# A change to a kernel

A Trainium2 kernel in Tile. Each change is traced through the code before it is run; then its result is given, and at the end why.

## The inputs

From the reference program:

~~~python
D_MODEL = 1024
BATCH = 1
SEQ = 512
DEPTH = 2
N_MIXERS = 2
N_A = (DEPTH + 1) // 2
N_B = DEPTH // 2
D_RNN = D_MODEL
LRU_BLOCKS = 16
LRU_BW = D_RNN // LRU_BLOCKS
LRU_CONV = 4
LRU_C = 8.0
RWKV_N = 64
RWKV_H = D_MODEL // RWKV_N
R_DECAY = 64
R_AAA = 64
R_GATE = 160
GN_EPS = 64e-5
D_FF = 3 * D_MODEL
FFN_CONV = 3
RMS_EPS = 1e-6
kernel_name = 'hybrid_rglru_rwkv7_convffn'
_drawn_inputs = setup_inputs
def setup_inputs(seed: int = 0) -> dict:
    key = jax.random.key(seed)
    ks = iter(jax.random.split(key, 48))
    f32 = jnp.float32
    nrm = lambda shape, scale: jax.random.normal(next(ks), shape, f32) * scale
    uni = lambda shape, lo, hi: jax.random.uniform(next(ks), shape, f32, lo, hi)
    d = D_MODEL
    u_a = uni((N_A, D_RNN), 0.9, 0.999)
    a_init = u_a ** (1.0 / LRU_C)
    return {
        'x': nrm((BATCH, SEQ, d), 1.0),
        'lru_norm': 1.0 + nrm((N_A, d), 0.02),
        'lru_w_in': nrm((N_A, d, 2 * D_RNN), d ** -0.5),
        'lru_b_in': nrm((N_A, 2 * D_RNN), 0.01),
        'lru_conv_w': nrm((N_A, LRU_CONV, D_RNN), LRU_CONV ** -0.5),
        'lru_conv_b': nrm((N_A, D_RNN), 0.01),
        'lru_gate_w': nrm((N_A, 2, LRU_BLOCKS, LRU_BW, LRU_BW), LRU_BW ** -0.5),
        'lru_gate_b': nrm((N_A, 2, LRU_BLOCKS, LRU_BW), 0.01),
        'lru_lambda': jnp.log(a_init) - jnp.log1p(-a_init),
        'lru_w_out': nrm((N_A, D_RNN, d), D_RNN ** -0.5),
        'lru_b_out': nrm((N_A, d), 0.01),
        'rwkv_norm': 1.0 + nrm((N_B, d), 0.02),
        'rwkv_mix': uni((N_B, 6, d), 0.0, 1.0),
        'rwkv_w_rkv': nrm((N_B, 3, d, d), d ** -0.5),
        'rwkv_w0': uni((N_B, d), -5.0, -1.0),
        'rwkv_w1': nrm((N_B, d, R_DECAY), d ** -0.5),
        'rwkv_w2': nrm((N_B, R_DECAY, d), 0.1 * R_DECAY ** -0.5),
        'rwkv_a0': nrm((N_B, d), 0.1),
        'rwkv_a1': nrm((N_B, d, R_AAA), d ** -0.5),
        'rwkv_a2': nrm((N_B, R_AAA, d), 0.1 * R_AAA ** -0.5),
        'rwkv_g1': nrm((N_B, d, R_GATE), d ** -0.5),
        'rwkv_g2': nrm((N_B, R_GATE, d), R_GATE ** -0.5),
        'rwkv_k_k': 0.85 + nrm((N_B, d), 0.05),
        'rwkv_k_a': 1.0 + nrm((N_B, d), 0.05),
        'rwkv_r_k': nrm((N_B, RWKV_H, RWKV_N), 0.1),
        'rwkv_ln_w': 1.0 + nrm((N_B, d), 0.02),
        'rwkv_ln_b': nrm((N_B, d), 0.01),
        'rwkv_w_out': nrm((N_B, d, d), d ** -0.5),
        'ffn_norm': 1.0 + nrm((DEPTH, d), 0.02),
        'ffn_w_up': nrm((DEPTH, d, 2 * D_FF), d ** -0.5),
        'ffn_conv_w': nrm((DEPTH, FFN_CONV, D_FF), FFN_CONV ** -0.5),
        'ffn_conv_b': nrm((DEPTH, D_FF), 0.01),
        'ffn_w_down': nrm((DEPTH, D_FF, d), D_FF ** -0.5),
        'final_norm': 1.0 + nrm((d,), 0.02),
    }
def setup_inputs(seed=0):
    import zlib
    import numpy as np
    out = dict(_drawn_inputs(seed))
    spreads = {}
    factors = {'lru_norm': 3.71,
     'lru_gate_b': 8.0,
     'lru_b_out': 16.467,
     'rwkv_norm': 3.418,
     'rwkv_w1': 8.0,
     'rwkv_w2': 8.0,
     'rwkv_a0': 2.97,
     'rwkv_a1': 3.14,
     'rwkv_a2': 3.123,
     'rwkv_k_k': 3.48,
     'rwkv_ln_w': 50.344,
     'rwkv_ln_b': 64.0,
     'ffn_conv_b': 28.751,
     'final_norm': 8.036,
     'ffn_norm': 8.0}
    for name, (base, spread) in spreads.items():
        noise = np.random.default_rng([zlib.crc32(name.encode()), seed]).standard_normal(out[name].shape)
        drawn = base * np.exp(spread * noise) if base else spread * noise
        out[name] = __import__('jax').numpy.asarray(drawn.astype(out[name].dtype))
    for name, factor in factors.items():
        out[name] = (out[name] * factor).astype(out[name].dtype)
    return out
~~~

## The kernel

This version passes the check below. Parts that the changes do not touch are left out, as marked.

~~~python
from contextlib import ExitStack
import concourse.bass as bass
import concourse.tile as tile
from concourse import mybir
from concourse.masks import make_identity
F32 = mybir.dt.float32
F32R = mybir.dt.float32r
AF = mybir.ActivationFunctionType
ALU = mybir.AluOpType
AX = mybir.AxisListType
PSUM = bass.MemoryType.PSUM
DRAM = bass.MemoryType.DRAM
NOSYNC = mybir.DependencyInfo(mybir.DependencyClass.NoSync, mybir.DependencyReason.DATA)
P = 128
D = 1024
T = 512
KB = D // P
DFF = 3072
FB = DFF // P
C = 64
NC = T // C
EPS = 1e-6
GN_EPS = 64e-5
DECAY_C = 0.6065306597126334
N4 = 21
WARM = 17
HALVES = (3, 5, 7, 9, 11)
PARAMS = [
    [("lru_b_in", 16), ("lru_conv_w", 32), ("lru_conv_b", 8),
     ("lru_gate_b", 16), ("lru_lambda", 8), ("lru_b_out", 8),
     ("rwkv_norm", 8), ("rwkv_w0", 8), ("rwkv_a0", 8), ("rwkv_k_k", 8), ("lru_norm", 8)],
    [("rwkv_mix", 48), ("rwkv_k_a", 8), ("rwkv_r_k", 8), ("rwkv_ln_w", 8),
# ... lines 33 to 37 left out
    def full(name, lead, groups):
        for g in groups:
            for k in range(0, 8, 2):
                yield name, lead, k * P, g * 512, 2
# ... lines 42 to 59 left out
class Kernel:
    def __init__(self, ctx, tc, I, out):
        self.ctx, self.tc, self.nc, self.I, self.out = ctx, tc, tc.nc, I, out
    def mm3(self, ps, w, x, start, stop, more=False):
        wh, wl = w
        xh, xl = x
        mm = lambda *a, **kw: self.nc.tensor.matmul(ps, *a, skip_group_check=more, **kw)
        mm(wh, xh, start=start, stop=False)
        mm(wh, xl, start=False, stop=False)
        mm(wl, xh, start=False, stop=stop)
    def push(self, task, lane=0):
        self.tasks[lane].append(task)
    def background(self, n, lane=0):
        tasks = self.tasks[lane]
        self.due[lane] += n
        while self.due[lane] >= 1:
            self.due[lane] -= 1
            while tasks and next(tasks[0], None) is None:
                tasks.pop(0)
    def need(self, what):
        while what not in self.done:
            self.background(1)
    def drain(self):
        for lane, tasks in enumerate(self.tasks):
            while tasks:
                self.background(1, lane)
        self.due = [0, 0, 0]
    def bank(self, name="ps"):
        return self.psum.tile([P, 512], F32, tag="bank", name=name, bufs=8)
    def b4(self, dt, shape, name):
        return self.xsp.tile([P] + list(shape), dt, tag="b4", name=name, bufs=N4)
    def pair(self, name):
        t = self.b4(F32R, (2, T), name)
        return t[:, 0], t[:, 1]
    def split(self, src, hi, lo, dve=False, pin=False):
        put = (self.nc.vector.tensor_copy if dve else self.nc.scalar.copy)(hi, src)
        if pin:
            self.tc.keep_in_program_order(put)
        self.pin(put)
        self.pin(self.nc.vector.tensor_tensor(lo, src, hi.bitcast(F32), ALU.subtract))
    def pin(self, ins):
        return self.tc.keep_in_program_order(ins) if self.starting else ins
    def plan_weights(self):
        I = self.I
# ... lines 104 to 106 left out
        def piece(w, r0, c0, k):
            return I["weights"][index[w + (r0, c0, k)]].rearrange("p (k c) -> p k c", k=k)
        def add(w, r0, c0, k=2):
            plan.append((piece(w, r0, c0, k), k, False, None))
        def full(w, groups, rows=8):
            for g in groups:
                for k in range(0, rows, 2):
                    add(w, k * P, g * 512)
        def ffn(l):
            up, dn = ("ffn_w_up", (l,)), ("ffn_w_down", (l,))
            def gu(six):
                for n in range(2 * six, 2 * six + 2):
                    self.quads.append(len(plan))
                    a = lambda i, j: piece(up, j * 512, (1 - i) * DFF + n * 256, 4)
                    if n in HALVES:
                        for first, more in (((0, 0), None), ((1, 1), (1, 0)), ((0, 1), None), ((1, 0), (0, 0)), ((1, 1), None)):
                            plan.append((a(*first), 4, True, more and a(*more)))
                    else:
                        for i, j in ((1, 0), (0, 0), (1, 1), (0, 1)):
                            plan.append((a(i, j), 4, False, None))
                self.quads.append(len(plan))
            def dd(row, n):
                for g in range(2):
                    for k in range(0, n, 2):
                        add(dn, row + k * P, g * 512)
# ... lines 132 to 152 left out
    def weights_load(self, upto):
        while self.n_load < min(upto, len(self.plan)):
# ... lines 155 to 159 left out
            else:
                for j in range(k):
                    self.nc.sync.dma_start(raw[:, j], src[:, j])
                    if j == 0:
                        self.nc.sync.dma_start(self.pv[:, 0:P], self.I["params"][:, 0:P])
            if more is not None:
                self.nc.gpsimd.dma_start(raw, more, accum_op=ALU.add)
            self.loaded[i] = raw
            self.n_load += 1
    def weights_split(self, upto, pin=False, between=None):
        while self.n_split < min(upto, len(self.plan)):
            i = self.n_split
# ... lines 172 to 179 left out
            for j in range(k) if i == 0 else [slice(0, k)]:
                self.split(raw[:, j], hi[:, j], lo[:, j], dve=i == 0 and j == 0, pin=pin)
                if j == 0:
                    between()
            self.splitted[i] = (hi, lo)
            self.n_split += 1
    def next_weights(self, ahead=2):
        while self.plan[self.n_used][2]:
            self.n_used += 1
        i = self.n_used
        self.weights_load(i + 3)
        self.weights_split(i + ahead)
        self.n_used += 1
        return self.splitted.pop(i)
    def project_gen(self, xs, evac, nob=4, kb=8, kc=2, join=2, early=None, x0=0, ahead=2):
        pss = [self.bank(f"acc{o}") for o in range(nob)]
        n = kb // kc
        for cs in [[c] for c in range(n - join)] + [list(range(max(n - join, 0), n))]:
            first = early and cs[0] == 0
            ws = [self.next_weights(1 if first else ahead) for _ in cs]
            if first:
                (wh, wl), = ws
                for part, (w, x) in enumerate(((wh, xs[0][0]), (wl, xs[0][0]), (wh, xs[0][1]))):
                    for o in range(nob):
                        ins = self.nc.tensor.matmul(pss[o], w[:, 0, o * P : (o + 1) * P], x, start=part == 0, stop=False)
                        self.tc.keep_in_program_order(ins)
                early()
                self.weights_split(2, pin=True)
            for o in range(nob):
                for c, (wh, wl) in zip(cs, ws):
                    for k in range(1 if first else 0, kc):
# ... lines 211 to 213 left out
                        if k % 2:
# ... lines 215 to 218 left out
                            yield c + 1 if last else c if half else 0
    def project(self, *args, after=None, rate=2, rate1=0, **kw):
        for c in self.project_gen(*args, **kw):
            self.background(rate)
            self.background(rate1, 1)
            if c and after:
                after(c - 1)
    def setup(self):
        self.tasks, self.due, self.done, self.starting = ([], [], []), [0, 0, 0], set(), True
        nc, tc, ctx = self.nc, self.tc, self.ctx
        self.const = ctx.enter_context(tc.tile_pool(name="const", bufs=1))
        self.psum = ctx.enter_context(tc.tile_pool(name="psum", bufs=1, space=PSUM))
        self.xsp = ctx.enter_context(tc.tile_pool(name="xsp", bufs=1))
        dram = ctx.enter_context(tc.tile_pool(name="dram", bufs=1, space=DRAM))
        self.xd = dram.tile([P, KB, T], F32, name="xd")
        self.tgd = dram.tile([160, T], F32, name="tgd")
        c = self.const
        self.x = c.tile([P, KB, T], F32, tag="x", name="x", bufs=1)
        c.tile([P, 24], F32, name="pad")
        self.ident = c.tile([P, P], F32, name="ident")
        make_identity(nc, self.ident)
        self.inv_d = c.tile([P, 1], F32, name="inv_d")
        nc.vector.memset(self.inv_d, 1.0 / D)
        self.mhalf = c.tile([P, 1], F32, name="mhalf")
        nc.scalar.mul(self.mhalf, self.inv_d, -0.5 * D)
        self.pv = c.tile([P, 4 * P], F32, name="pv")
# ... lines 245 to 250 left out
    def params_rest(self):
        nc = self.nc
        self.om = self.const.tile([P, 48], F32, name="om")
        self.oka = self.const.tile([P, 8], F32, name="oka")
        self.nkk = self.const.tile([P, 8], F32, name="nkk")
        pin = self.tc.keep_in_program_order
        pin(nc.vector.tensor_scalar(self.om, self.vec("rwkv_mix", 0, 48), -1.0, 1.0, ALU.mult, ALU.add))
        pin(nc.vector.tensor_scalar(self.oka, self.vec("rwkv_k_a", 0, 8), -1.0, 1.0, ALU.mult, ALU.add))
        pin(nc.vector.tensor_scalar(self.nkk, self.vec("rwkv_k_k", 0, 8), -1.0, None, ALU.mult))
        yield 1
    def vec(self, name, i, n=1):
        c = self.col[name] + i
        return self.pv[:, c : c + n]
    def norm_begin(self):
        self.sqacc = self.xsp.tile([P, T], F32, tag="sq", name="sqacc", bufs=3)
    def scaled_block(self, cb, gain, room=None):
        nc = self.nc
        xb = self.x[:, cb, :]
        hi, lo = room or self.pair(f"xs{cb}")
        self.pin(nc.scalar.mul(hi, xb, gain))
        self.pin(nc.vector.scalar_tensor_tensor(lo, xb, gain, hi.bitcast(F32), ALU.mult, ALU.subtract))
        return hi, lo
    def norm_block(self, cb, gain, room=None):
        x = self.scaled_block(cb, gain, room)
        self.squares(cb)
        return x
    def squares(self, cb):
        nc, xb = self.nc, self.x[:, cb, :]
        if cb == 0:
            self.pin(nc.scalar.activation(self.sqacc, xb, AF.Square))
        else:
            sq = self.xsp.tile([P, T], F32, tag="sq", name="sq", bufs=3)
            self.pin(nc.scalar.activation(sq, xb, AF.Square))
            self.pin(nc.vector.tensor_tensor(self.sqacc, self.sqacc, sq, ALU.add))
    def norm_end(self, rbs):
        nc = self.nc
        ps = self.bank("ssq")
        for b in range(4):
            nc.tensor.matmul(ps[:, b : b + 1], self.sqacc[:, b * P : (b + 1) * P], self.inv_d, start=True, stop=True)
        ms = self.xsp.tile([P, 4], F32, tag="ms", name="ms", bufs=2)
        self.pin(nc.vector.tensor_scalar(ms, ps[:, :4], EPS, None, ALU.add))
        yield from self.inverse_root(ms, rbs)
    def inverse_root(self, ms, rbs):
        nc = self.nc
        rs = self.rs = self.xsp.tile([P, 4], F32, tag="rs", name="rs", bufs=2)
        nc.gpsimd.tensor_tensor(rs, ms, self.mhalf.to_broadcast([P, 4]), ALU.pow)
        yield 1
        pb = self.bank("rbc")
        for b in range(4):
            nc.tensor.matmul(pb[:, b * P : (b + 1) * P], rs[:, b : b + 1].to_broadcast([P, P]), self.ident, start=True, stop=True)
        rb = self.xsp.tile([P, T], F32, tag="sq", name="rb", bufs=3)
        nc.scalar.copy(rb, pb)
        rbs.append(rb)
        yield 1
# ... lines 305 to 319 left out
        def block(cb):
            xs.append(self.scaled_block(cb, self.vec("lru_norm", cb)))
        return xs, block
    def lru(self):
        nc, tc, I = self.nc, self.tc, self.I
        xs, block = self.load_x()
        with tc.tile_pool(name="lru", bufs=1) as pool:
            def t(tag, bufs, dt=F32, n=T):
                return pool.tile([P, n], dt, tag=tag, name=tag, bufs=bufs)
            self.weights_split(1, between=lambda: block(0))
            def blocks():
                for cb in range(2, KB):
                    block(cb)
                    yield 1
                for cb in range(KB):
                    self.squares(cb)
                    yield 1
                self.done.add("squares")
            pool.tile([P, 56], F32, name="pad")
            gh = pool.tile([P, 8, P], F32R, name="gh")
            gl = pool.tile([P, 8, P], F32R, name="gl")
            nsp, sp, hsp, cb2, nb, gbi = (pool.tile([P, 8], F32, name=n) for n in ("nsp8", "sp8", "hsp8", "cb2", "nb", "gbi"))
            half = lambda e: slice(e * 64, e * 64 + 64)
            inorder = {}
            def behind(name, ins):
                if name in inorder:
                    tc.add_manual_dep(ins.ins, inorder[name].ins.name, NOSYNC, reason="tables")
                return ins
            def gate_weights():
                lam = self.vec("lru_lambda", 0, 8)
                y, s, s2 = (pool.tile([P, 8], F32, name=n) for n in ("spy", "sps", "sps2"))
                self.pin(nc.scalar.activation(y, lam, AF.Abs))
                nc.scalar.activation(y, y, AF.Exp, scale=-1.0)
                nc.vector.tensor_scalar(s, y, 2.0, None, ALU.add)
                nc.vector.reciprocal(s, s)
                nc.vector.tensor_tensor(s, s, y, ALU.mult)
                nc.vector.tensor_tensor(s2, s, s, ALU.mult)
                nc.vector.tensor_scalar(sp, s2, 1.0 / 17, None, ALU.mult)
                yield 1
                for j in range(7, 0, -1):
                    nc.vector.scalar_tensor_tensor(sp, sp, 1.0 / (2 * j + 1), s2, ALU.add, ALU.mult)
                nc.vector.tensor_scalar(sp, sp, 1.0, None, ALU.add)
                yield 1
                nc.vector.tensor_tensor(sp, sp, s, ALU.mult)
                nc.vector.tensor_scalar(sp, sp, 16.0, None, ALU.mult)
                nc.vector.tensor_scalar(s, lam, -8.0, 0.0, ALU.mult, ALU.max)
                nc.vector.tensor_tensor(sp, sp, s, ALU.add)
                nc.vector.tensor_scalar(nsp, sp, -1.0, None, ALU.mult)
                nc.vector.tensor_scalar(hsp, sp, 0.5, None, ALU.mult)
                bu = self.vec("lru_b_in", 8, 8)
                self.pin(nc.vector.tensor_tensor(cb2, self.vec("lru_conv_w", 0, 8), self.vec("lru_conv_w", 8, 8), ALU.add))
                for j in range(2, 4):
                    nc.vector.tensor_tensor(cb2, cb2, self.vec("lru_conv_w", 8 * j, 8), ALU.add)
                nc.vector.tensor_tensor(cb2, cb2, bu, ALU.mult)
                nc.vector.tensor_tensor(cb2, cb2, self.vec("lru_conv_b", 0, 8), ALU.add)
                self.pin(nc.vector.tensor_scalar(nb, bu, -1.0, None, ALU.mult))
                yield 1
                for e in range(2):
                    self.pin(nc.scalar.copy(gbi[half(1 - e)], self.vec("lru_gate_b", 8, 8)[half(e)]))
                yield from self.params_rest()
                self.starting = False
                graw = self.b4(F32, (8, P), "graw")
                nc.sync.dma_start(graw, I["gates"])
                yield 1
                yield 1
                self.split(graw, gh, gl)
                yield 1
            st, us, rbs = {}, {}, []
            root = self.norm_end(rbs)
            held = []
            def taken(o, ps):
                held.append((o, ps))
                if o == 0:
                    self.need("squares")
                    next(root)
                elif o == 2:
                    next(root)
                while rbs and held:
                    take(*held.pop(0))
            def take(b, ps):
                u = us[b] = t("u", 4, n=T + 3)
                nc.vector.tensor_copy(u[:, 0:3], nb[:, b : b + 1].to_broadcast([P, 3]))
                nc.vector.tensor_tensor(u[:, 3:], ps, rbs[0], ALU.mult)
            def gates(b):
                u = us.pop(b)
                xr = t("xr", 3)
                cw = lambda j: self.vec("lru_conv_w", j * 8 + b)
                nc.vector.tensor_scalar(xr, u[:, 0:T], cw(0), cb2[:, b : b + 1], ALU.mult, ALU.add)
                for j in range(1, 4):
                    nc.vector.scalar_tensor_tensor(xr, u[:, j : j + T], cw(j), xr, ALU.mult, ALU.add)
                yield 1
                xh, xl = t("xrs", 4, F32R), t("xrs", 4, F32R)
                self.split(xr, xh, xl)
                yield 1
# ... lines 414 to 429 left out
            def recur(bs):
                for b in bs:
                    inorder["sqrt"] = behind("th", nc.scalar.activation(st[b][2], st[b][2], AF.Sqrt))
                    nc.vector.tensor_tensor(st[b][1], st[b][1], st[b][2], ALU.mult)
                    yield 1
                for b in bs:
                    r, i, th = st[b]
                    last = behind("sqrt", nc.scalar.activation(r, r, AF.Exp, scale=nsp[:, b : b + 1]))
                    nc.vector.scalar_tensor_tensor(i, r, 1.0, i, ALU.add, ALU.mult)
                    nc.vector.tensor_tensor_scan(i, r, i, 0.0, ALU.mult, ALU.add)
                    yield 1
                inorder["exp"] = last
            outs = {}
            yn = {}
            def branch(b, ps):
                yn[b] = t("yn", 4)
                nc.vector.tensor_tensor(yn[b], ps, rbs[0], ALU.mult)
            def gated(bs):
                for b in bs:
                    behind("exp", nc.scalar.activation(yn[b], yn[b], AF.Gelu_apprx_tanh, bias=self.vec("lru_b_in", b)))
                    yield 1
                for b in bs:
                    hs = st[b][1]
                    nc.vector.tensor_tensor(hs, hs, yn[b], ALU.mult)
                    if b % 2:
                        oh, ol = self.pair("out")
                    else:
                        ox = pool.tile([P, 2, T], F32R, tag="out", name="out", bufs=4)
                        oh, ol = ox[:, 0], ox[:, 1]
                    self.split(hs, oh, ol)
                    outs[b] = (oh, ol)
                    yield 1
            self.push(blocks())
            self.push(gate_weights())
            for g in range(2):
                self.project(xs, (lambda o, ps: take(4 + o, ps)) if g else taken, rate=1.2, join=2 if g else 1, early=None if g else lambda: block(1))
                for b in (0, 1, 2, 3) if g == 0 else (4, 5):
                    self.push(gates(b))
            self.push(recur(range(4)))
            for b in (6, 7):
                self.push(gates(b))
            self.push(recur(range(4, 8)))
            for g in range(2):
                self.project(xs, lambda o, ps: branch(g * 4 + o, ps), rate=1.9)
                self.push(gated(range(g * 4, g * 4 + 4)))
            xs2 = {}
            self.norm_begin()
            def fin(b, ps):
                xb = self.x[:, b, :]
                nc.vector.scalar_tensor_tensor(xb, ps, self.vec("lru_b_out", b), xb, ALU.add, ALU.add)
                xs2[b] = self.norm_block(b, self.vec("ffn_norm", b))
            for g in range(2):
                self.project(outs, lambda o, ps: fin(g * 4 + o, ps), rate=1.7)
        return xs2
    def ffn(self, l, xs, finish, after=None):
        nc, tc = self.nc, self.tc
        last = l == 1
        with tc.tile_pool(name=f"ffn{l}", bufs=1) as pool:
            def t(tag, bufs, dt=F32, n=T):
                return pool.tile([P, n], dt, tag=tag, name=tag, bufs=bufs)
            rbs, norm = [], []
            gpads = [pool.tile([P, 2, T + 2], F32, name=f"gpad{i}") for i in range(2)]
            for u in gpads:
                nc.vector.memset(u[:, :, 0:2], 0.0)
            late = []
            xtok = None
            if last:
                xtok = pool.tile([P, 4, D], F32, name="xtok")
            def by_tokens():
                for b in range(4):
                    for h in range(2):
                        ps = self.bank("xtk")
                        for j in range(4):
                            nc.tensor.transpose(ps[:, j * P : (j + 1) * P], self.x[:, h * 4 + j, b * P : (b + 1) * P], self.ident)
                        nc.scalar.copy(xtok[:, b, h * 512 : (h + 1) * 512], ps)
                        yield 1
            def start(c):
                if c == 0:
                    norm.append(self.norm_end(rbs))
                    next(norm[0])
                elif c == 1:
                    next(norm[0])
                    if last:
                        self.push(by_tokens())
            H = T // 2
            two = lambda ps: ps.rearrange("p (e t) -> p e t", e=2)
            sums = [pool.tile([P, 2, 4, H], F32R, tag="xt", name="xt", bufs=4) for _ in range(4)]
            gain = lambda b: self.vec("ffn_norm", l * 8 + b)
            def operands():
                n1, t2, t3, t4 = sums
                def parts(t, k, f):
                    nc.scalar.copy(t[:, 0, k], f)
                    nc.vector.tensor_tensor(t[:, 1, k], f, t[:, 0, k].bitcast(F32), ALU.subtract)
                stt = nc.vector.scalar_tensor_tensor
                minus = pool.tile([P, 4], F32, name="minus")
                nc.vector.tensor_scalar(minus, self.vec("ffn_norm", l * 8 + 4, 4), -1.0, None, ALU.mult)
                for k in range(4):
                    x1, x2 = self.x[:, k, :], self.x[:, 4 + k, :]
# ... lines 528 to 543 left out
            def hidden(n):
                if last and n // 2 % 2:
                    if n == 2:
                        self.drain()
                    if n % 2 == 0:
                        self.xhid = self.const.tile([P, 2, 2, 2, T], F32R, tag="x", name="hid", bufs=1)
                    return self.xhid[:, n % 2]
                if n == 0:
                    pool.tile([P, 16], F32, name="pad")
                return pool.tile([P, 2, 2, T], F32R, tag="hid", name="hid", bufs=2 if last else 4)
            rb = lambda u, v: rbs[0][:, u:v].unsqueeze(1).to_broadcast([P, 2, v - u])
            tt, stt = nc.vector.tensor_tensor, nc.vector.scalar_tensor_tensor
            class Pair:
                def __init__(pair, n):
                    pair.n, pair.gp = n, gpads[n % 2]
                    pair.w, pair.bank, pair.s = {}, {}, {}
                def gate(pair, e):
                    if not e:
                        pair.ge = pool.tile([P, 2, T], F32, tag="ge", name="ge", bufs=2)
                    fb = 2 * pair.n + e
                    cv = t("cv", 2)
                    cw = lambda j: self.vec(f"ffn_conv_w{l}", j * FB + fb)
                    nc.scalar.activation(cv, pair.gp[:, e, 0:T], AF.Identity, bias=self.vec(f"ffn_conv_b{l}", fb), scale=cw(0))
                    for j in range(1, 3):
                        nc.vector.scalar_tensor_tensor(cv, pair.gp[:, e, j : j + T], cw(j), cv, ALU.mult, ALU.add)
                    nc.scalar.activation(pair.ge[:, e], cv, AF.Gelu_apprx_tanh)
                def room(pair):
                    pair.hid = hidden(pair.n)
                    hids.extend((pair.hid[:, e, 0], pair.hid[:, e, 1]) for e in range(2))
            class Whole(Pair):
                order = (("G0", "U0", "G1", "U1"), ())
                def weights(pair, p):
                    pass
# ... lines 577 to 661 left out
            def ahead(j):
                while made[0] < min(j, len(seq)):
                    n, p = seq[made[0]]
                    if n not in pairs:
                        pairs[n] = kind(n)(n)
                    pairs[n].weights(p)
                    made[0] += 1
# ... lines 669 to 684 left out
            def down(n, b0, blocks, between, then):
                final = n == 11
                pieces = blocks // 2
                for g in range(2):
                    if last:
                        pss = [self.bank(f"acc{o}") for o in range(4)]
                        end = final and g == 1
                        for cs in [range(pieces)] if g else [(i,) for i in range(pieces)]:
# ... lines 693 to 695 left out
                            for b in range(4):
                                s = slice(b * P, (b + 1) * P)
                                for m in (slice(0, 256), slice(256, 512)) if end and b == 3 else (slice(0, 512),):
                                    ps = (self.bank("acc4") if m.start else pss[b])[:, m]
                                    for c, (wh, wl) in zip(cs, ws):
                                        for k in range(2):
                                            kk = c * 2 + k
                                            hh, hl = hids[b0 + kk]
                                            nc.tensor.matmul(ps, hh[:, s], wh[:, k, m], start=kk == 0, stop=False)
                                            nc.tensor.matmul(ps, hl[:, s], wh[:, k, m], start=False, stop=False)
                                            nc.tensor.matmul(ps, hh[:, s], wl[:, k, m], start=False, stop=kk == blocks - 1)
                                    if cs[-1] == pieces - 1:
                                        m = slice(g * 512 + m.start, g * 512 + m.stop)
# ... lines 709 to 716 left out
                        def ev(o, ps):
                            b = g * 4 + o
                            xb = self.x[:, b, :]
                            nc.vector.tensor_tensor(xb, xb, ps, ALU.add)
                            if final:
                                finish(b, room)
                        def hook(c):
                            if not g and c == 0:
                                between()
                            elif not g and c == pieces - 1:
                                then()
                        self.project(hids, ev, kb=blocks, join=2 if g else 1, rate=0.5 if final else 2, after=hook, x0=b0)
            rooms = []
            def room(b):
                if b % 2 == 0:
                    rooms.append(pool.tile([P, 2, 2, T], F32R, tag="xt", name="hx", bufs=4))
                return rooms[-1][:, b % 2, 0], rooms[-1][:, b % 2, 1]
            for n in range(3, 12, 2):
                products((n, 7))
                if n == 11 and not last:
                    self.norm_begin()
                    self.push(self.lora_weights())
                down(n, 2 * n - 6, 4 if n < 11 else 8, lambda: products((n, 4)), lambda: ahead(at[0] + 2))
            if not last:
# ... lines 741 to 744 left out
        def scaled(t, raw, vec, i, n):
            v = vec[:, i * 8 : i * 8 + 8].unsqueeze(2).to_broadcast([P, KB, n])
            nc.vector.tensor_tensor(t, raw, v, ALU.mult)
# ... lines 748 to 778 left out
    def rwkv(self):
        nc, tc = self.nc, self.tc
        x = self.x
        with tc.tile_pool(name="rbig", bufs=1) as big:
            big.tile([P, 32], F32, name="pad")
            PC = big.tile([P, KB, NC], F32, name="PC")
            selk = big.tile([P, KB, 32], F32, name="selk")
            early = [big.tile([P, 2, 2, T], F32R, tag=f"LT{i}", name=f"early{i}", bufs=1) for i in range(2)]
            again = lambda name, *shape, dt=F32: big.tile([P] + list(shape), dt, tag=name, name=name, bufs=1)
            self.LT, self.big = lambda i: again(f"LT{i}", 32, C), big
            with tc.tile_pool(name="rl", bufs=1) as pool:
                AR, BK = ([again(f"{part}{i}", 4, 4, 4 * C) for i in range(2)] for part in ("AR", "BK"))
                mk, mr = self.rwkv_lora_k(pool, AR, BK, early)
            LTs = {}
            with tc.tile_pool(name="rk", bufs=1) as pool:
                mv = self.rwkv_krv(pool, mk, mr, AR, BK, PC, selk, LTs)
            with tc.tile_pool(name="rch", bufs=1) as pool:
                return self.rwkv_chunks(pool, mv, AR, BK, PC, selk, LTs, again)
    def mix(self, i, cb, at=None, late=False, dve=(False, False)):
        nc, h = self.nc, self.x
        mt = self.xsp.tile([P, T], F32, tag="sq", name="mt", bufs=3)
        v = self.om[:, i * 8 + cb : i * 8 + cb + 1]
        if dve[0]:
            nc.vector.tensor_scalar(mt, h[:, cb, :], v, None, ALU.mult)
        else:
            m = nc.scalar.mul(mt, h[:, cb, :], v)
# ... lines 805 to 810 left out
    def mixes(self, i, out):
        for cb in range(len(out), KB):
            out.append(self.mix(i, cb, late=True, dve=(False, True) if i == 0 else (True, False)))
            yield 1
    @staticmethod
    def inner(t, b):
        return t[b // 4][:, b % 4, :, C : 3 * C].rearrange("p c (q t) -> p c q t", t=C)
    @staticmethod
    def outer(t, b):
        return t[b // 4][:, b % 4].rearrange("p c (q t) -> p c q t", t=C)[:, :, 0::3, :]
    @staticmethod
    def bytok(t):
        return t.rearrange("p (c q t) -> p c q t", q=2, t=C)
    def rwkv_lora(self, xs):
        nc = self.nc
        self.drain()
        L = self.lora
# ... lines 828 to 831 left out
        def first(*keys):
            for key in keys:
                ps[key] = self.bank("l" + key)
            for cb in range(KB):
                for key in keys:
                    self.mm3(ps[key], w(key, cb), xs[cb], cb == 0, cb == KB - 1)
                if cb in (2, 3) and not rbs:
                    next(norm)
        def first_g2():
            ps["g2"] = self.bank("lg2")
            for cb in range(KB):
                xh, xl = xs[cb]
                nc.tensor.matmul(ps["g2"], L["g2"][:, cb].rearrange("p e n -> p (e n)"), xh, start=cb == 0, stop=cb == KB - 1)
            for cb in range(KB):
                nc.tensor.matmul(ps["g2"][0:64], L["g2"][:, cb, 0], xs[cb][1], start=False, stop=cb == KB - 1, skip_group_check=True)
        def mixes(n):
            for cb in range(len(self.mk), n):
                nc.vector.scalar_tensor_tensor(self.x[:, cb, :], self.x[:, cb, :], self.vec("rwkv_norm", cb), rbs[0], ALU.mult, ALU.mult)
                self.mk.append(self.mix(1, cb))
# ... lines 851 to 857 left out
    def rwkv_lora_k(self, pool, AR, BK, early):
        nc, I = self.nc, self.I
        (ps, rb), mk = self.first, self.mk
        def shifted(cur, old, name):
            f = pool.tile([P, T], F32, tag="lf", name=name, bufs=2)
            g = pool.tile([P, T + 1], F32, tag="lo", name=name, bufs=1)
            nc.vector.memset(g[:, 0:1], 0.0)
            nc.vector.tensor_tensor(g[:, 1:], old, rb, ALU.mult)
            nc.vector.tensor_tensor(f, cur, rb, ALU.mult)
            nc.vector.tensor_tensor(f, f, g[:, 0:T], ALU.add)
            return f
        tw, ta = pool.tile([P, T], F32R, name="tw"), pool.tile([P, T], F32R, name="ta")
# ... lines 870 to 877 left out
        def gate():
# ... lines 879 to 882 left out
            f2 = pool.tile([P, T], F32, tag="lf", name="lf2", bufs=2)[0:64]
            f3 = pool.tile([P, T + 1], F32, tag="lo", name="lf3", bufs=1)[0:32]
# ... lines 885 to 893 left out
        def second():
            keep = pool.tile([P, 2, C], F32, name="keep")
# ... lines 896 to 909 left out
            for b in range(KB):
                s = slice(b * P, (b + 1) * P)
                pw, pa = self.bank("l2w"), self.bank("l2a")
                for ps, (hi, lo), x in ((pw, ws[0], tw), (pa, ws[1], ta)):
                    nc.tensor.matmul(ps, hi[:, s], x, start=True, stop=False)
                    nc.tensor.matmul(ps, lo[:, s], x, start=False, stop=True)
                yield 1
                sg = pool.tile([P, T], F32, tag="sg", name="sg", bufs=2)
# ... lines 918 to 922 left out
                if b == 1:
                    yield from gate()
        self.push(second())
        mr = []
        def rest():
            for cb in range(4):
                v = early[cb // 2]
                mr.append(self.mix(0, cb, (v[:, cb % 2, 0], v[:, cb % 2, 1]), dve=(False, True)))
                yield 1
        self.push(rest())
        self.project(mk, lambda o, ps: nc.scalar.copy(self.outer(BK, o), self.bytok(ps)), rate=1.9)
        self.drain()
        return mk, mr
    def rwkv_krv(self, pool, mk, mr, AR, BK, PC, selk, LTs):
        nc = self.nc
        def t(tag, bufs):
            return pool.tile([P, T], F32, tag=tag, name=tag, bufs=bufs)
        sel = pool.tile([P, 4, 40], F32, name="sel")
        n8 = pool.tile([P, 4, 40], F32, name="n8")
# ... lines 942 to 952 left out
        def selection():
            psb = self.bank("back")
            for j in range(4):
                nc.tensor.transpose(psb[0:40, j * P : (j + 1) * P], sel[:, j, :], self.ident)
            backs.append(self.b4(F32R, (4 * P,), "back")[0:40])
            nc.scalar.copy(backs[0], psb[0:40, :])
        ppads = [pool.tile([P, NC, C + 1], F32, name=f"ppad{i}") for i in range(2)]
# ... lines 960 to 962 left out
        def prepare(g):
# ... lines 964 to 998 left out
            pv = pt.rearrange("p (c j w) -> p c j w", c=4, w=32)[:, :, :, 0:2]
            nc.vector.tensor_scalar(n8[:, :, 0:8].rearrange("p c (j e) -> p c j e", e=2), pv, 1e-24, None, ALU.max)
            for part in (32, 0):
                nc.vector.reciprocal(n8[:, :, part : part + 8], n8[:, :, 0:8])
# ... lines 1003 to 1020 left out
        def ev_r(b, ps):
            self.need(("r", b))
            rr = self.outer(AR, b)
            nc.vector.tensor_tensor(rr, bytok(ps), rr, ALU.mult)
        def trail(i, out, counts):
            gen = self.mixes(i, out)
            return lambda c: [next(gen, None) for _ in range(counts[c])]
        self.push(prepare(0))
        mv = []
        self.project(mk, lambda o, ps: nc.scalar.copy(self.outer(BK, 4 + o), bytok(ps)), after=trail(0, mr, (0, 0, 2, 2)), rate=1.2, ahead=3)
        self.push(prepare(1))
        self.push(self.solve(0, AR, BK, LTs), 1)
        self.project(mr, lambda o, ps: ev_r(o, ps), rate=0.4, rate1=1.2)
        self.project(mr, lambda o, ps: ev_r(4 + o, ps), after=trail(2, mv, (4, 2, 2, 2)), rate=1.3, rate1=0.9)
# ... lines 1035 to 1037 left out
    def project_tokens(self, xs, evac):
        nc = self.nc
        pss = [self.bank(f"acc{o}").rearrange("p (e n) -> p e n", e=2) for o in range(2)]
        for c in range(2):
            wh, wl = self.next_weights()
            for b in range(4):
                s = slice(b * P, (b + 1) * P)
                ps = pss[b // 2][:, b % 2, :]
                for k in range(4):
                    kk = c * 4 + k
                    hh, hl = xs[kk]
                    nc.tensor.matmul(ps, hh[:, s], wh[:, k, :], start=kk + b % 2 == 0, stop=False)
                    nc.tensor.matmul(ps, hl[:, s], wh[:, k, :], start=False, stop=False)
                    nc.tensor.matmul(ps, hh[:, s], wl[:, k, :], start=False, stop=kk == 7 and b % 2 == 1)
                    if k % 2:
                        if kk == 7 and b % 2:
                            evac(b // 2, pss[b // 2])
                        yield 1
    def solve(self, H, AR, BK, LTs):
# ... lines 1057 to 1060 left out
        O = self.b4(F32, (32, 32), "O")
        if H:
            v = self.big.tile([P, 2, 32, 32], F32, tag="LT1", name="DA", bufs=1)
# ... lines 1064 to 1085 left out
        if not H:
            A = self.b4(F32, (32, 32), "A")
        nc.vector.transpose(A, D0.rearrange("p u t -> p t u"))
        tmp = D0.rearrange("p u t -> p (u t)")
        X = self.b4(F32, (32, 32), "X")
# ... lines 1091 to 1099 left out
        LT = LTs[H] = self.LT(H)
# ... lines 1101 to 1134 left out
    def rwkv_chunks(self, pool, mv, AR, BK, PC, selk, LTs, again):
        nc, tc, I = self.nc, self.tc, self.I
        V = self.x.rearrange("p k t -> p (k t)").rearrange("p (c n) -> p c n", c=4)
        half = lambda i: slice(i * 64, i * 64 + 64)
        rts = pool.tile([P, 4, C], F32, name="rts")
        e1 = pool.tile([P, 2, 2, C], F32, name="e1")
        decay = pool.tile([P, KB, 2, NC], F32, name="decay")
# ... lines 1142 to 1146 left out
        masks = pool.tile([P, 3, 2, C], F32, name="masks")
# ... lines 1148 to 1156 left out
        bons = [pool.tile([P, 4, 8], F32, name=f"bon{i}") for i in range(2)]
        def tokens(g):
            n = g * 256
            return self.project_tokens(mv, lambda e, ps: nc.scalar.copy(V[:, 2 * e : 2 * e + 2, n : n + 256], ps))
        def load_lnw(H):
            t = pool.tile([P, 8, C], F32, tag="lnw", name="lnw", bufs=1)
            nc.sync.dma_start(t.rearrange("p b i -> p (b i)"), I["rwkv_ln_w"][0, H * 512 : H * 512 + 512].unsqueeze(0).to_broadcast([P, 512]))
            lnws.append(t)
        def groups(n):
            out = []
            for g in range(2):
                m = n - g
                if 0 <= m < 2 * NC:
                    H, c = m // NC, m % NC
                    out.append((g, slice(2 * g, 2 * g + 2), H, c, c // 2, c % 2))
            return out
        def prep_begin(n):
            W, tu = self.b4(F32, (2, 4, P), "W"), self.b4(F32, (2, 4 * P), "tu")
            sets[n] = (W, *(tu[:, i].rearrange("p (i t) -> p i t", t=P) for i in range(2)))
            for g, bs, H, c, c2, q in groups(n):
                if c == 0:
                    nc.gpsimd.memset(tu[half(1 - q), 1, bs.start * P : bs.stop * P], 0.0)
        def prep_s(n):
            gs = groups(n)
            W = sets[n][0]
# ... lines 1182 to 1212 left out
        def fill(i):
            for lane in range(3):
                self.background(self.fills[lane][i], lane)
        def step(n, between):
# ... lines 1217 to 1240 left out
            for i, h, (g, bs, H, c, c2, q) in live:
                kh, bh = half(q), half(1 - q)
                if c:
                    nc.tensor.matmul(pd[kh, i, h], self.ident[bh, bh], uv[bh, 2 * g + i, half(h)], start=i + h == 0, stop=False,
                                     tile_position=(64 - q * 64, q * 64))
            pu, py = by_head(self.bank("pu")), by_head(self.bank("py"))
            for i, h, (g, bs, H, c, c2, q) in heads:
# ... lines 1248 to 1250 left out
                r = rts[bh, b] if h == q else AR[H][bh, b, c2, q * P + q * C : q * P + q * C + C]
                tc.keep_in_program_order(nc.tensor.matmul(py[kh, i, h], r, uv[bh, b, half(h)], start=i + h == 0, stop=False,
                                                          tile_position=(64 - q * 64, q * 64)))
            for g, bs, H, c, c2, q in gs:
# ... lines 1255 to 1273 left out
            for g, bs, H, c, c2, q in gs:
                if g == 0 and q == 0:
                    ytok[H, c2] = pool.tile([P, 4, P], F32, tag="ytok", name="ytok", bufs=3)
# ... lines 1277 to 1279 left out
        def tail(H, c2):
            y = ytok[H, c2].rearrange("p b (h i) -> p (b h) i", h=2)
            wide = lambda ap: ap.unsqueeze(2).to_broadcast([P, 8, C])
            sm = lambda name: self.xsp.tile([P, 8, C], F32, tag="sq", name=name, bufs=3)
            mu, var = (pool.tile([P, 8], F32, tag=k, name=k, bufs=2) for k in ("mu", "var"))
# ... lines 1285 to 1311 left out
        def bonus(H):
# ... lines 1313 to 1326 left out
            bt = self.xsp.tile([P, T], F32, tag="sq", name="bt", bufs=3)
# ... lines 1328 to 1334 left out
            yield 1
        def gate_weights():
            tg, tg2, w, w2 = (self.b4(F32, (n,), "g2raw") for n in (T, T, D, D))
            nc.sync.dma_start(tg, self.tgd[0:P, :])
            nc.sync.dma_start(w, I["rwkv_g2"][0, 0:P])
            for e in range(3):
                r = slice(e * 32, e * 32 + 32)
                nc.sync.dma_start(tg2[r], self.tgd[P:160, :])
                nc.sync.dma_start(w2[r], I["rwkv_g2"][0, P:160])
            for _ in range(6):
                yield 1
            tgs = self.pair("tgs")
            self.split(tg, *tgs)
            yield 1
            ts, ws = self.b4(F32R, (T,), "tgs2")[0:96], self.b4(F32R, (D,), "g2s")[0:96]
            for t, raw, r in ((ts, tg2, slice(32, 64)), (ws, w2, slice(64, 96))):
                nc.scalar.copy(t, raw[0:96])
                nc.vector.tensor_tensor(t[r], raw[r], t[r].bitcast(F32), ALU.subtract)
            yield 1
            wp = self.b4(F32R, (D,), "g2h"), self.b4(F32R, (D,), "g2l")
            self.split(w, *wp)
            g2.extend([tgs, ts, wp, ws])
            yield 1
        def gate_mm(b):
            tgs, ts, (ah, al), ws = g2
            s = slice(b * P, (b + 1) * P)
            ps = self.bank("pgt")
            self.mm3(ps, (ah[:, s], al[:, s]), tgs, True, False)
            nc.tensor.matmul(ps, ws[:, s], ts, start=False, stop=True)
            return ps
        def gate_mul(b, ps):
            yb = self.xsp.tile([P, T], F32, tag="sq", name="yg", bufs=3)
            nc.vector.tensor_tensor(yb.rearrange("p (c t) -> p c t", c=4), y[:, b], ps.rearrange("p (c t) -> p c t", c=4), ALU.mult)
            if b % 4 == 0:
                yv.append(again(f"BK{b // 4}", 4, 2, T, dt=F32R))
            ys[b] = yv[-1][:, b % 4, 0], yv[-1][:, b % 4, 1]
            self.split(yb, *ys[b])
        def first_half():
            for b in range(4):
                gate_mul(b, gate_mm(b))
                yield 1
            nc.sync.dma_start(xr, self.xd)
            xs = [ys[b] for b in range(4)]
            def ev(b, ps):
                nc.vector.tensor_tensor(xr[:, b, :], xr[:, b, :], ps, ALU.add)
            for g in range(4):
                yield from self.project_gen(xs, lambda o, ps: ev(g * 2 + o, ps), 2, 4, 4)
        N = 2 * NC
# ... lines 1383 to 1405 left out
        def trail():
            for t in list(tails):
                if next(t) == 2:
                    tails.remove(t)
# ... lines 1410 to 1435 left out
        def fin(b, ps):
            nc.vector.tensor_tensor(self.x[:, b, :], xr[:, b, :], ps, ALU.add)
            xs[b] = self.norm_block(b, self.vec("ffn_norm", 8 + b))
# ... lines 1439 to 1442 left out
    def run(self):
# ... lines 1444 to 1448 left out
        def spill(b, room):
            nc.sync.dma_start(self.xd[:, b, :], self.x[:, b, :])
            hs.append(self.norm_block(b, self.vec("rwkv_norm", b), room(b)))
# ... lines 1452 to 1454 left out
        def finish(b, n, xt, pool):
            if not fgs:
                fgs.append(pool.tile([P, 2, D], F32, tag="xt", name="fg", bufs=4)[:, 0])
                nc.gpsimd.dma_start(fgs[0], self.I["final_norm"].unsqueeze(0).to_broadcast([P, D]))
                fgs.append(pool.tile([P, 4, 6], F32, name="fss"))
# ... lines 1460 to 1462 left out
            sq = self.xsp.tile([P, T], F32, tag="sq", name="fsq", bufs=3)
# ... lines 1464 to 1484 left out
def hybrid_kernel(tc, I, out):
    with ExitStack() as ctx:
        Kernel(ctx, tc, I, out).run()
_INS = ["rwkv_w2", "rwkv_a2", "rwkv_g2", "rwkv_ln_w", "final_norm"]
# ... lines 1489 to 1512 left out
def kernel(**inputs):
# ... lines 1514 to 1518 left out
    for name, a in layouts(inputs).items():
        a = _np.ascontiguousarray(a)
        arrays[f"in_{name}_dram"] = a
        aps[name] = nc.dram_tensor(f"in_{name}_dram", a.shape, mybir.dt.from_np(a.dtype), kind="ExternalInput").ap()
    out = nc.dram_tensor("out_0_dram", (1, T, D), F32, kind="ExternalOutput").ap()
# ... lines 1524 to 1528 left out
~~~

## The check

Each version is built for the chip and then run in the instruction-level simulator with its race detector on. The run must end, and the outputs must be finite and agree with the reference within bounds. A version can fail by a data race, a semaphore race, a deadlock, NaN or inf, wrong values, a read of memory that it has not written, or a refusal by the build. The simulator fills memory that was never written with NaN and refuses most reads of bytes that still belong to an earlier tile. Tile gives a tile its slot at its first write; tiles of one tag take their slots in the order in which the code first writes them, while other ready work may be reordered; a deadlock over slots is found when the kernel is built. The race detector takes semaphore waits and drains, with what follows from them, as order. Queue order serves between TensorE's matmuls and transposes, except in the row-tile case below; on another engine it does not order a compute instruction's write after an earlier compute instruction's read, whatever the distance. It also counts as data races, when nothing orders them, two engines on one PSUM bank and 32-partition quadrant, reads included; two matmuls from different row tiles of one tiling mode into one bank and quadrant; and two Pool instructions in which different Q7 cores both read or both write the same 16 partitions, the cores being counted from each operand's start partition. A wait on an engine's compute instruction covers its earlier compute instructions. Most reads of SBUF or PSUM bytes last written under another tensor's name are refused, padding included.

## Change 1, to the kernel above

~~~diff
--- before.py
+++ after.py
@@ -350,7 +350,7 @@
                 y, s, s2 = (pool.tile([P, 8], F32, name=n) for n in ("spy", "sps", "sps2"))
                 self.pin(nc.scalar.activation(y, lam, AF.Abs))
                 nc.scalar.activation(y, y, AF.Exp, scale=-1.0)
-                nc.vector.tensor_scalar(s, y, 2.0, None, ALU.add)
+                self.pin(nc.vector.tensor_scalar(s, y, 2.0, None, ALU.add))
                 nc.vector.reciprocal(s, s)
                 nc.vector.tensor_tensor(s, s, y, ALU.mult)
                 nc.vector.tensor_tensor(s2, s, s, ALU.mult)
@@ -377,12 +377,12 @@
                 for e in range(2):
                     self.pin(nc.scalar.copy(gbi[half(1 - e)], self.vec("lru_gate_b", 8, 8)[half(e)]))
                 yield from self.params_rest()
-                self.starting = False
                 graw = self.b4(F32, (8, P), "graw")
                 nc.sync.dma_start(graw, I["gates"])
                 yield 1
                 yield 1
                 self.split(graw, gh, gl)
+                self.starting = False
                 yield 1
             st, us, rbs = {}, {}, []
             root = self.norm_end(rbs)
@@ -392,6 +392,7 @@
                 if o == 0:
                     self.need("squares")
                     next(root)
+                    self.push(gate_weights())
                 elif o == 2:
                     next(root)
                 while rbs and held:
@@ -460,7 +461,6 @@
                     outs[b] = (oh, ol)
                     yield 1
             self.push(blocks())
-            self.push(gate_weights())
             for g in range(2):
                 self.project(xs, (lambda o, ps: take(4 + o, ps)) if g else taken, rate=1.2, join=2 if g else 1, early=None if g else lambda: block(1))
                 for b in (0, 1, 2, 3) if g == 0 else (4, 5):
~~~

### Trace

1. Hunks in order.
   - Hunk 1 wraps the `s = y + 2.0` write in `self.pin`. It touches [P, 8] tiles `sps` and `spy` on VectorE.
   - Hunk 2 moves `self.starting = False` from before `graw` to after `self.split(graw, gh, gl)`. No buffer changes; the graw split, and other splits traced in that stretch, become pinned.
   - Hunk 3 adds `self.push(gate_weights())` in `taken`, at `o == 0`, after `need("squares")` and `next(root)`.
   - Hunk 4 removes the same push from after `self.push(blocks())`. Hunks 3 and 4 shift when `nsp, sp, hsp, cb2, nb, gbi, gh, gl` and `params_rest` are traced.

2. Hunk 1: is the pinned operand legal, and is its input written? `y` is written by the Abs and Exp activations just above it. `pin` only returns `keep_in_program_order(ins)` while `starting` is true. Data dependencies still give the cross-engine wait, since Tile makes all semaphores. Program order agrees with data order here, so no cycle arises from this line.

3. Hunk 2: can the longer pinned stretch close a cycle? The pinned copy reads `graw`, whose DMA is issued on `nc.sync` with no pinned predecessor of its own. The subtraction follows the copy it reads. Splits of weight pieces traced in between are pinned in the order in which they are traced, and each reads a raw piece loaded earlier. No later-traced instruction is needed by an earlier pinned one in the printed lines. The inside of `weights_load` is partly left out.

4. Hunks 3 and 4: is the generator pushed exactly once, ahead of its consumers in the queue? `taken` is the evac only for `g == 0`, and `o == 0` comes once. `gates(0..3)` are pushed after that `project` returns, so they queue behind `gate_weights`. `cb2`, `gbi`, `gh` and `nsp` are therefore safe for `gates` and `recur`.

5. Another consumer is not a queued task. `take` runs `nc.vector.tensor_copy(u[:, 0:3], nb[:, b : b + 1].to_broadcast([P, 3]))`. It runs from `while rbs and held`, so it starts once the second `next(root)` at `o == 2` appends `rb`. Is `nb` written by then?
   - The only printed writer is `self.pin(nc.vector.tensor_scalar(nb, bu, -1.0, ...))`, in the third segment of `gate_weights`. One yield follows the `1.0 / 17` line, one follows the Horner loop, and the third follows `nb`.
   - So three background steps are needed between the push and `taken(2)`.

6. Counting the yields. Group 0 has `kb=8, kc=2`, so n = 4; `join=1` makes cs = [0], [1], [2], [3]. The yield sits under `if k % 2`, with k reaching 1 once per (c, o). The first piece starts k at 1 and also yields four times. The evac call is among the left-out lines, but its place must be at the last piece, per o. Pieces 0 to 2 give 12 yields before `taken(0)`.
   - `due[0]` grows by 12 × 1.2 = 14.4, which is 14 steps with 0.4 left.
   - `blocks()` has 6 + 8 = 14 yields, all consumed, but `done.add` is not reached yet.

7. `taken(0)`: `need("squares")` calls `background(1)`, making due 1.4 and giving one step. `blocks` ends, returns None and is popped.
   - Before the change the inner `while` went on to `next(tasks[0])`, which ran segment 1 of `gate_weights`.
   - After the change the list is empty. Due is 0.4, `next(root)` runs, and then the push happens.

8. The yield after o = 0 makes due 1.6: segment 1, with 0.6 left. The yield after o = 1 makes due 1.8: segment 2, with 0.8 left. At `taken(2)`, `next(root)` appends `rb`, and `take(0)`, `take(1)` and `take(2)` are traced. Segment 3 has not been traced.
   - The old code had segments 1, 2 and 3 done at this point, which agrees with its passing.
   - Any whole number of steps in `need` leaves the fraction 0.4, so 0.4 + 2.4 = 2.8 still gives two steps.

9. Consequence: the `tensor_copy` reads `nb`, a bufs=1 tile with no earlier write. Tile derives dependencies from access history in tracing order, so the later write becomes a write after this read, not its producer. Nothing can bring the value forward. The bytes under `nb` are unwritten under that name when they are read.

10. Weighing. Hunks 1 and 2 show no fault. The read of `nb` ahead of its first write is fixed by counts and holds on every schedule. The forecast is a refused read of never-written memory. A lesser chance is that the builder reports it as a slot cycle, because the slot is given at first write and that write follows the read; NaN is a further lesser form.

Verdict before the run: it reads memory that it has not written, or goes out of bounds (chance of passing: 4 in 100).

### Result

The version read memory that it had not written, or went out of bounds.

~~~text
RuntimeError: Attempt to read data for sbuf tensor nb_134 (id: 25) accessed memory that's uninitialized
~~~

## Trying a fix

Steps 5 to 9 of the trace found it: the message names `nb_134` as read while uninitialized, the tile that `take` copies from before segment 3 of `gate_weights` is traced. A repair must trace that write before `rb` releases `take`, yet keep the push in `taken`.

~~~diff
--- before.py
+++ after.py
@@ -374,4 +374,5 @@
                 nc.vector.tensor_tensor(cb2, cb2, self.vec("lru_conv_b", 0, 8), ALU.add)
                 self.pin(nc.vector.tensor_scalar(nb, bu, -1.0, None, ALU.mult))
+                self.done.add("nb")
                 yield 1
                 for e in range(2):
@@ -395,4 +396,5 @@
                     self.push(gate_weights())
                 elif o == 2:
+                    self.need("nb")
                     next(root)
                 while rbs and held:
~~~

`need("nb")` runs the queue until segment 3 is traced, so `nb` is written before `take(0)`. From 0.8 due it takes one step and leaves 0.8, the same progress as in the passing kernel. `gbi`, `om` and `graw` then follow as before. The tile space does not change. What remains is the longer pinned stretch of hunk 2, whose graw and weight splits might close a slot cycle; that seems unlikely. Chance of passing: 86 in 100.

The patched version passed the check.

The run confirms that `nb` is now written before `take` reads it; the patched version was not run on a chip. The patch cures the fault: `need("nb")` holds whatever the step counts are, while the forecast's 0.8 due rests on left-out lines for the evac call. It gives up deferring segment 3 past the second `next(root)`. The longer pinned stretch passed in this version but was not tested alone.

## Why change 1 failed

The deciding rule is that Tile orders accesses as traced, so a write traced after a read cannot supply it; that memory never written may as a rule not be read comes from the check. In the earlier passing kernel the push directly after `blocks()` let `need("squares")` run segment 1 early, so segment 3 was traced before `taken(2)`. A chip would be harmed too (not run): by the code, the first three columns of `u` would take whatever bytes lay there, and the convolution reads them.

The trace in hindsight. The forecast was right, and by the real cause. Steps 5 to 9 decided it, and a recount of their numbers agrees. Step 6 rested on left-out lines of `project_gen` for the place of the evac call; the message agrees with that reading but does not show the counts. Step 3 left the inside of `weights_load` open, and the patched version, which keeps the longer pinned stretch and passed, shows that no cycle closes in that build. The result also settles step 10's doubt: the read was refused, with no slot cycle and no NaN reported.

To carry over. When a push of a background generator is moved later, count the steps left before each consumer that runs outside the queue, such as an evac callback, and check that the segment writing each tile it reads has been traced by then.
